# A change to a kernel

A Trainium2 kernel in raw Bass. Each change is traced through the code before it is run; then its result is given, and at the end why.

## The inputs

From the reference program:

~~~python
D_MODEL = 1024
BATCH = 1
SEQ = 256
DEPTH = 1
DEC_BATCH = 8
DEC_SEQ = 4
PAST_LEN = 2048
PAGE_SIZE = 128
RW_HEADS = 8
RW_HEAD_DIM = 64
RW_WIDTH = RW_HEADS * RW_HEAD_DIM
DECAY_LORA = 64
ICLR_LORA = 64
GATE_LORA = 128
RW_PROJ = 3 * RW_WIDTH + DECAY_LORA + ICLR_LORA + GATE_LORA
GN_EPS = 64e-5
CONV_WIDTH = D_MODEL - RW_WIDTH
CONV_GROUPS = 8
CONV_K = 31
LN_EPS = 1e-5
MIX_WIDTH = RW_WIDTH + CONV_WIDTH
IN_PROJ = RW_PROJ + 2 * CONV_WIDTH
N_MEM = 256
X_HEADS = 4
X_HEAD_DIM = D_MODEL // X_HEADS
ATTN_SCALE = X_HEAD_DIM ** -0.5
N_EXPERTS = 32
TOP_K = 4
D_EXPERT = D_MODEL
SWIGLU_LIMIT = 7.0
SWIGLU_ALPHA = 1.702
NORM_EPS = 1e-5
kernel_name = "hybrid_rwkv7_conformer_memxattn_moe_step"
~~~

The reference program's inputs, by name, type and shape:

~~~text
x_prompt: float32 [1, 256, 1024]
x_sample: float32 [8, 4, 1024]
mem_prompt: float32 [1, 256, 1024]
state_shift: float32 [1, 8, 1792]
state_wkv: float32 [1, 8, 8, 64, 64]
state_conv: float32 [1, 8, 30, 512]
cache_mem_k: float32 [1, 8, 256, 4, 256]
cache_mem_v: float32 [1, 8, 256, 4, 256]
g_mix: float32 [1, 1024]
w_in: float32 [1, 1024, 2816]
mu_shift: float32 [1, 1792]
w0: float32 [1, 512]
w_decay_up: float32 [1, 64, 512]
a0: float32 [1, 512]
w_iclr_up: float32 [1, 64, 512]
w_glora_up: float32 [1, 128, 512]
k_k: float32 [1, 512]
k_a: float32 [1, 512]
r_k: float32 [1, 8, 64]
gn_g: float32 [1, 512]
gn_b: float32 [1, 512]
dw_w: float32 [1, 31, 512]
dw_b: float32 [1, 512]
cln_g: float32 [1, 512]
cln_b: float32 [1, 512]
w_out: float32 [1, 1024, 1024]
g_xattn: float32 [1, 1024]
g_mem: float32 [1, 1024]
w_q: float32 [1, 1024, 1024]
w_mk: float32 [1, 1024, 1024]
w_mv: float32 [1, 1024, 1024]
w_o: float32 [1, 1024, 1024]
g_moe: float32 [1, 1024]
w_router: float32 [1, 1024, 32]
b_router: float32 [1, 32]
w_moe_gate: float32 [1, 32, 1024, 1024]
b_moe_gate: float32 [1, 32, 1024]
w_moe_up: float32 [1, 32, 1024, 1024]
b_moe_up: float32 [1, 32, 1024]
w_moe_down: float32 [1, 32, 1024, 1024]
b_moe_down: float32 [1, 32, 1024]
g_final: float32 [1024]
~~~

## The kernel

This version passes the check below. Parts that the changes do not touch are left out, as marked.

~~~python
from contextlib import ExitStack
import concourse.bass as bass
from concourse import mybir
F32 = mybir.dt.float32
I32 = mybir.dt.int32
ALU = mybir.AluOpType
ACT = mybir.ActivationFunctionType
AX = mybir.AxisListType
P = 128
D = 1024
KT = D // P
SEQ = 256
NB, NT = 8, 4
TOK = SEQ + NB * NT
TT = 3
TAIL = TOK - 2 * 128
NE, TOPK = 32, 4
CAP = 64
ROUNDS = -(-TOK // CAP)
PAIRS = NE // 2
# ... lines 21 to 31 stand in the diff
TAPS = 31
PEXT = 1 + SEQ + NB * (1 + NT)
EXT = TAPS - 1 + SEQ + NB * (TAPS - 1 + NT)
CH = 64
NC = 5
# ... lines 37 to 40 left out
LEVELS = (2, 4, 8, 16, 32)
TOKENS = (slice(0, 3 * CH), slice(3 * CH, SEQ + NB * NT))
SAMPLE_BANK = (6, 3, 4, 5)
LATE_TAPS = (17, 21, 25, 28, 31)
W_IN_ORDER = (14, 15, 18, 19, 16, 20, 17, 21, 12, 13, 4, 5, 6, 7, 0, 1, 2, 3, 8, 9, 10, 11)
# ... lines 46 to 52 stand in the diff
FRONT = ([("w_in", n, n % 2) for n in range(6)] + [("w_mk", n, n) for n in range(2)] + [("w_mv", n, n) for n in range(2)]
         + [("w_out", n, n) for n in range(2)] + [("w_q", n, 2 + n) for n in range(2)]
         + [("cache_k", n, (4 + n) % 6) for n in range(4)] + [("cache_v", n, 2 + n) for n in range(4)]
         + [("w_o", n, n) for n in range(2)])
FRONT_FILLS = [sum(f[2] == i for f in FRONT) for i in range(SLOTS)]
def front_fill(name, part):
    at = [f[:2] for f in FRONT].index((name, part))
    slot = FRONT[at][2]
    return slot, sum(f[2] == slot for f in FRONT[:at])
LOADS = 12 * PAIRS
def load_of(q, n, c):
    return 12 * q + 2 * n + c
# ... lines 65 to 71 stand in the diff
PER_ROUND = [len({asked(l) for l in range(LOADS) if slot_of(asked(l)) == i}) for i in range(SLOTS)]
OPENED = 6
def frees(n, c):
    return c == 0 or n in (0, 2)
USED = sum(frees(n, c) for n in range(6) for c in range(2))
def used_up_to(load):
    return OPENED + sum(frees(l % 12 // 2, l % 2) for l in range(load + 1))
# ... lines 79 to 85 left out
def stored(l, w, c, last=False):
# ... lines 87 to 92 left out
def build(nc, A, O):
    with ExitStack() as ctx:
        def sb(name, shape, dt=F32):
            return ctx.enter_context(nc.sbuf_tensor(name, shape, dt))
        def sem(name):
            return ctx.enter_context(nc.semaphore(name))
        def part(base, at, *dims):
            n = 1
            for d in dims:
                n *= d
            a = base[:, at:at + n]
            names = "abcd"[:len(dims)]
            if len(dims) == 1:
                return a
# ... lines 107 to 118 stand in the diff
                return ring[:, i * SLOT:(i + 1) * SLOT]
            at = (i - RING) * SLOT if i < 8 else SPARE + (i - 8) * SLOT
            return arena[:, at:at + SLOT]
# ... lines 122 to 128 stand in the diff
            return const[:, at:at + n]
        def V(name, c=0):
# ... lines 131 to 140 stand in the diff
        memT = part(arena, 2304, KT, MEM)
        QBp = part(arena, 0, NC - 1, CT, P)
        memK = part(arena, 4352, KT, MEM)
        memV = part(arena, 6400, 2, D)
# ... lines 145 to 150 left out
        QK = part(arena, 12984, NC, CT, 3 * CH)
# ... lines 152 to 156 left out
        shift_in = part(arena, 19384 + 1024, RW, NB)
# ... lines 158 to 163 left out
        probsT = part(arena, 15104, 2, 2, 4 * P)
        osam = part(arena, 17152, MEM)
        ssam = arena[:, 17408:17664]
        rs_mem = arena[:, 16536:16792]
# ... lines 168 to 196 stand in the diff
        others = part(const, 804, TT, NE + TOPK)
        dummy = eps[:, 2:3]
        dummy_ln = part(scratch, 13550, 1)
        sqsum = arena[:, 14336:14336 + TOK]
        mask = part(const, 912, TT, NE)
        comb = part(const, 1008, TT, NE + 2)
        pos = part(const, 1110, TT, NE + 2)
        esum = const[:, 1212:1215]
        ntop = const[:, 1215:1218]
        ssq = const[:, 1218:1221]
        sqx = part(arena, 10752, KT, TOK)
        rstd = ssq
        load = const[:, 1221:1222]
        sq_half = const[:, 1222:1226]
        sq_bias = const[:, 1226:1228]
        load_i = sb("load_i", [P, 1], I32)
        g_moe = vec[:, VEC["g_moe"]:VEC["g_moe"] + KT]
        before, iota = C("before"), C("iota")
# ... lines 215 to 257 left out
        psG, psU, psD, psT = (ps[:, b, :] for b in (4, 5, 6, 7))
# ... lines 259 to 262 left out
        NAMES = """x_in2 router_in wr_ready xsq down_done sum_ps x_in const_in mem_in lora_in shift_ld ext_ld sq_done log root kk_max h_done mem_h
# ... lines 264 to 272 left out
            ye_ready scat_done y_added comb_ready combT_ps combT_ready tail_ps piece0 piece1 piece2 out_ready out_sent round_pos dve_m""".split()
        S = {n: sem(n) for n in NAMES}
        slot_in = [sem(f"slot_in{i}") for i in range(SLOTS)]
# ... lines 276 to 279 left out
            def tell(name, ins, wait=True):
                ins.then_inc(S[name], 1)
                n[name] = n.get(name, 0) + 1
                if wait:
                    eng.wait_ge(S[name], n[name])
            return tell
        class Chain:
            def __init__(self, eng, s, base=0):
                self.eng, self.s, self.base, self.n = eng, s, base, 0
            def __call__(self, ins):
                ins.then_inc(self.s, 1)
                self.n += 1
# ... lines 292 to 297 stand in the diff
            sp.dma_start(xT[:, 4:, 0:TOK], A["xT"][:, 4:, :]).then_inc(S["x_in2"], 16)
            sp.dma_start(ring[:, D:2 * D], A["w_in"][0][:, D:2 * D]).then_inc(S["piece1"], 16)
            sp.dma_start(ring[:, 2 * D:SLOT], A["w_in"][0][:, 2 * D:]).then_inc(slot_in[0], 16)
            def fill(name, n, *waits):
# ... lines 302 to 304 left out
                src = A[name][n]
                dst = part(ring, i * SLOT, src.shape[1])
                sp.dma_start(dst, src).then_inc(slot_in[i], 16)
            sp.dma_start(memT, A["memT"]).then_inc(S["mem_in"], 16)
            sp.dma_start(shift_in, A["shift"]).then_inc(S["shift_ld"], 16)
            sp.dma_start(const[:, P:], A["const"][:, P:]).then_inc(S["const_in"], 16)
            fill("w_in", 1)
            sp.dma_start(lora_wa, A["lora_wa"]).then_inc(S["lora_in"], 16)
            sp.dma_start(lora_g, A["lora_g"]).then_inc(S["lora_in"], 16)
            for c in range(CT):
                sp.dma_start(ext[:, c, TAPS - 1 + SEQ:].rearrange("p (b t) -> p b t", b=NB)[:, :, 0:TAPS - 1],
                             A["conv"][:, c, :, :]).then_inc(S["ext_ld"], 16)
# ... lines 317 to 321 left out
            fill("w_mv", 1, ("mk_ps", 8))
            sp.wait_ge(S["z_ps"], 2 * NC - 1)
            sp.dma_start(S0s, A["states"]).then_inc(S["mem_in"], 16)
# ... lines 325 to 331 stand in the diff
            fill("cache_k", 0)
            sp.wait_ge(S["state_sent"], 16)
            fill("cache_k", 1)
            fill("cache_k", 2, ("wout_ps", 4))
# ... lines 336 to 349 stand in the diff
                    sp.dma_start(dst, A[name]).then_inc(S["ext_ld"], 16)
            def final_rows(r):
# ... lines 352 to 358 stand in the diff
                    sp.wait_ge(S["used"], r * (USED * PAIRS) + used_up_to(load))
                else:
                    sp.wait_ge(S["up_done" if n in (1, 3) else "down_done"], r * (2 * PAIRS) + (2 * q + 1 + (n in (3, 5))))
            def experts(r, q):
# ... lines 363 to 369 stand in the diff
                        sp.dma_start(whole_slot(i), w[e, :, :]).then_inc(slot_in[i], 16)
                        continue
                    for c in range(2):
                        load = load_of(q, n, c)
                        i = slot_of(load)
                        src = w[e, :, c * SLOT:(c + 1) * SLOT]
                        if opening and load in EARLY:
                            continue
                        if load < SLOTS:
# ... lines 379 to 394 stand in the diff
            RESULTS = [(O["y"][:, j, h * 512:(h + 1) * 512], y_out[j][:, h * 512:(h + 1) * 512]) for j in range(2) for h in range(2)]
            RESULTS.insert(2, (O["y_tail"], sq_tail))
            def results(r):
                for n, (dst, src) in enumerate(RESULTS):
                    sp.wait_ge(S["out_ready"], r * PARTS + n + 1)
                    sp.dma_start(dst, src).then_inc(S["out_sent"], 16)
            for q in range(PAIRS):
                experts(0, q)
            final_rows(0)
            sp.wait_ge(S["route_ready"], 2)
            n = sp.value_load(load_i[0:1, 0:1], min_val=0, max_val=TOK)
            results(0)
# ... lines 407 to 412 stand in the diff
                        results(r)
                        sp.wait_ge(S["out_sent"], r * (16 * PARTS) + 16 * PARTS)
                        sp.sem_inc(S["router_in"], 1)
            sp.wait_ge(S["out_sent"], 16 * PARTS)
# ... lines 417 to 419 left out
        def rounds(eng, step, closing, next_round=None):
            step(0, 0, 0, first=True)
            with eng.Fori(1, PAIRS - 1) as q:
# ... lines 423 to 425 left out
            step(0, PAIRS - 1, PAIRS - 1, last=True)
            closing(0)
            with eng.If(n > CAP):
                with eng.Fori(1, ROUNDS) as r:
                    with eng.If(n > r * CAP):
# ... lines 431 to 438 left out
        def _(pool):
# ... lines 440 to 453 left out
            pool.wait_ge(S["p_out"], 2 * RW)
# ... lines 455 to 457 left out
            pool.dma_start(O["shift"], shift_out[:, :, :]).then_inc(S["conv_sent"], 16)
# ... lines 459 to 488 left out
        def _(pe):
# ... lines 490 to 496 left out
            def linear(name, n, src, width, banks, done, first, reader, tiles=4, steps=None, after=None, raw=None, ready=None, between=None):
                i, f = front_fill(name, n)
                for m in range(tiles):
# ... lines 500 to 502 left out
                    elif m == raws:
                        pe.wait_ge(slot_in[i], 16 * (f + 1))
# ... lines 505 to 557 left out
            def mem_piece(i):
# ... lines 559 to 569 left out
                if first == 0:
                    pe.wait_ge(slot_in[slot_i], 16 * (f + 1))
# ... lines 572 to 647 left out
            def X(o, l, n, w, c):
                at = stored(l - 1, w, c)
# ... lines 650 to 653 left out
            for l, _ in enumerate(LEVELS):
# ... lines 655 to 658 left out
                for n in range(ns):
# ... lines 660 to 668 left out
                    for c in (order[0], order[2], order[1], order[3]):
                        at = order.index(c)
# ... lines 671 to 696 left out
            def inverse(o, n, c):
                at = stored(len(LEVELS) - 1 if n < NC - 1 else 0, 1, c, last=True)
# ... lines 699 to 731 left out
            def sample_w():
                take(7)
                heads(lambda c, h, o, *at: mm(ps[o, 7, c * CH:(c + 1) * CH], QK[o, LAST, c, 0:CH], Vtok[o, LAST, c, :])).then_inc(S["smp_ps"], 1)
# ... lines 735 to 744 left out
            def sample_u():
                take(7)
                heads(lambda c, h, o, *at: mm(ps[o, 7, c * CH:(c + 1) * CH], inverse(o, LAST, c), Wsam[o, c, :])).then_inc(S["smp_ps"], 1)
                readers[7] = [("smp_out", 3)]
            def sample_y():
                take(7)
                heads(lambda c, h, o, *at: mm(ps[o, 7, c * 32:(c + 1) * 32], Vtok[R[h], LAST, c, :], QK[R[h], LAST, c, CH:CH + 32], *at),
                      lambda c, h, o, *at: mm(ps[o, 7, c * 32:(c + 1) * 32], Usam[R[h], c, :], QB(LAST)[R[h], c, 0:32], *at)).then_inc(S["smp_ps"], 1)
# ... lines 753 to 764 left out
            def group_sums(n, late, x, bank):
                ts, per = TOKENS[late], 4 if late else 2
# ... lines 767 to 774 left out
            def group_mean(late):
                pe.wait_ge(S["y_out"], 4 if late else 3)
# ... lines 777 to 822 left out
            for n in range(NC - 1):
                was = S0T[n % 2]
                W, Y = (lambda o, c: ps[o, 0, c * CH:(c + 1) * CH]), (lambda o, c: ps[o, 2, c * CH:(c + 1) * CH])
                change = lambda o, c: ps[o, 3, c * CH:(c + 1) * CH]
                fresh = lambda c, h, o, *at: mm(W(o, c), QK[o, n, c, 0:CH], Vtok[o, n, c, :], *at)
                if n:
                    pe.wait_ge(S["s0_out"], n)
                    heads(fresh, lambda c, h, o, *at: mm(W(o, c), QR[o, c, n, 0:CH], was[o, c, :], *at)).then_inc(S["ws_ps"], 1)
                else:
                    heads(fresh).then_inc(S["ws_ps"], 1)
                beside_w(n)
                pe.wait_ge(S["ws_out"], n + 1)
                heads(lambda c, h, o, *at: mm(ps[o, 1, c * CH:(c + 1) * CH], inverse(o, n, c), Wsb[o, c, :])).then_inc(S["u_ps"], 1)
                beside_u(n)
                pe.wait_ge(S["u_out"], n + 1)
                heads(lambda c, h, o, *at: mm(change(o, c), QK[o, n, c, 2 * CH:], Vtok[o, n, c, :], *at),
                      lambda c, h, o, *at: mm(change(o, c), QB(n)[o, c, CH:], Usb[o, c, :], *at)).then_inc(S["st_ps"], 1)
                if n:
                    pe.wait_ge(S["y_out"], n)
                by_v = lambda c, h, o, *at: mm(Y(o, c), Vtok[o, n, c, :], QK[o, n, c, CH:2 * CH], *at)
                by_u = lambda c, h, o, *at: mm(Y(o, c), Usb[o, c, :], QB(n)[o, c, 0:CH], *at)
                if n:
                    heads(lambda c, h, o, *at: mm(Y(o, c), was[o, c, :], QR[o, c, n, CH:2 * CH], *at), by_v, by_u).then_inc(S["ys_ps"], 1)
# ... lines 846 to 849 left out
            def mixed(m, ks):
                i, f = front_fill("w_out", m // 4)
                pe.wait_ge(slot_in[i], 16 * (f + 1))
# ... lines 853 to 871 left out
            def x_squares():
                take(7)
                pe.wait_ge(S["h_done"], 3 * KT + 2)
                mm(ps[:, 7, 0:TOK], ones, xsq[:, 0, :]).then_inc(S["sum_ps"], 1)
# ... lines 876 to 888 left out
            for n in range(4):
                i, f = front_fill("cache_k", n)
                keys = part(ring, i * SLOT, 2, KT, MEM)
                pe.wait_ge(slot_in[i], 16 * (f + 1))
# ... lines 893 to 914 left out
            for m in range(2):
                last = nc.tensor.transpose(ps[:, 5, m * P:(m + 1) * P], ssam[:, m * P:(m + 1) * P], ident)
# ... lines 917 to 920 left out
            for n in range(4):
                i, f = front_fill("cache_v", n)
                vals = part(ring, i * SLOT, 2, 2, D)
                pe.wait_ge(slot_in[i], 16 * (f + 1))
# ... lines 925 to 931 left out
            for d in range(2):
                last = nc.tensor.transpose(ps[:, 7, d * P:(d + 1) * P], osam[:, d * P:(d + 1) * P], ident)
            last.then_inc(S["so_ps"], 1)
# ... lines 935 to 951 stand in the diff
                for j in range(2):
                    nc.tensor.matmul(psT[:, j * NE:(j + 1) * NE], logit_parts[:, j * P:(j + 1) * P], lane32, start=False, stop=True, skip_group_check=True)
                for d in range(2):
                    last = nc.tensor.matmul(psT[TAIL * d:TAIL * (d + 1), 2 * NE:3 * NE], logit_parts[:, SEQ:TOK], lane32,
                                            start=False, stop=True, skip_group_check=True)
                return last
            def square_sums(src, first, last):
                for j in range(2):
                    nc.tensor.matmul(psT[:, TT * NE + j:TT * NE + j + 1], src[:, j * P:(j + 1) * P], ones[:, 0:1],
                                     start=(first and j == 0), stop=last, skip_group_check=True)
                for d in range(4):
                    nc.tensor.matmul(psT[TAIL * d:TAIL * (d + 1), TT * NE + 2:TT * NE + 3], src[:, SEQ:TOK], ones[:, 0:1],
                                     start=False, stop=last, skip_group_check=True)
# ... lines 965 to 974 left out
            for j in range(2):
                for k in range(KT):
                    last = nc.tensor.matmul(psY_of[j][:, k * P:(k + 1) * P], xT[:, k, j * P:(j + 1) * P], ident,
                                            start=(k % 4 == 0), stop=True, skip_group_check=True)
                last.then_inc(S["xt_done"], 1)
            for k in range(4):
                for d in range(2):
                    last = mm(psU[TAIL * d:TAIL * (d + 1), k * P:(k + 1) * P], xT[:, 4 * d + k, SEQ:TOK], ident)
# ... lines 983 to 985 left out
            ranks = psG[:, 0:TT * NE].rearrange("p (j e) -> p j e", e=NE)
            nc.tensor.matmul(ranks[:, 0:2, :], before, mask[:, 0:2, :], start=True, stop=False, skip_group_check=True)
            nc.tensor.matmul(ranks[:, 1:3, :], ones, mask[:, 0, :].unsqueeze(1).broadcast_to([P, 2, NE]), start=False, stop=False, skip_group_check=True)
            nc.tensor.matmul(ranks[:, 2, :], ones, mask[:, 1, :], start=False, stop=False, skip_group_check=True)
# ... lines 990 to 996 stand in the diff
                    if pieces and k % 4 < 3:
                        pe.wait_ge(S[LAST_ROWS[k // 4][k % 4]], r * 16 + (48 if k == 2 else 32))
                    elif whole and k == 0 or not whole and k % 4 == 0 or pieces and k % 4 == 3:
                        come = slot_of(asked(load))
# ... lines 1001 to 1008 stand in the diff
                    if opening and n == 0 or k % 4 == 3 and frees(n, k // 4):
                        last.then_inc(S["used"], 1)
                if done and k == KT - 1:
                    last.then_inc(S[done], 1)
            def biases(p):
                for out, b, o in ((psG, b_gate, slice(0, NE)), (psU, b_up, slice(NE, 2 * NE))):
                    for h in range(2):
                        last = nc.tensor.matmul(out[AT[h], :], one_e[o, p, :], b[:, h * 512:(h + 1) * 512],
                                                start=(out is psU), stop=(out is psG), skip_group_check=True)
# ... lines 1018 to 1024 stand in the diff
                    last = nc.tensor.transpose(to[:, j * P:(j + 1) * P], wpick[:, j, p, :, :].rearrange("t a c -> t (a c)"), ident)
                last.then_inc(S["wpickT_done"], 1)
            def dispatch(to, halves=False):
                for k in range(4):
                    for d in range(2):
                        o = slice(TAIL * d, TAIL * (d + 1))
                        nc.tensor.matmul(to[:, (4 * d + k) * P:(4 * d + k + 1) * P], h_tail[o, k * P:(k + 1) * P], pick[o, 2, :, :],
                                         start=(k == 0), stop=False, skip_group_check=True)
                for k in range(KT):
                    for j in range(2):
                        last = nc.tensor.matmul(to[:, k * P:(k + 1) * P], h_tok[:, j, k * P:(k + 1) * P], pick[:, j, :, :],
                                                start=False, stop=(j == 1), skip_group_check=True)
# ... lines 1037 to 1042 left out
            def tail_and_load():
                pe.wait_ge(S["xe_ready"], 3)
                pe.wait_ge(S["htok_ready"], 4)
                for k in range(2):
                    for d in range(4):
                        last = mm(psD[TAIL * d:TAIL * (d + 1), k * P:(k + 1) * P], x_tail[:, 2 * d + k, :], ident)
                last.then_inc(S["xt_done"], 1)
                for i in range(TT):
                    last = mm(psT[:, 0:NE], first32 if i == 2 else ones, mask[:, i, :], i == 0, i == TT - 1)
                last.then_inc(S["pos_ps"], 1)
            def next_round(r):
                pe.wait_ge(S["y_added"], r * PAIRS + 1)
                pe.wait_ge(S["out_ready"], r * PARTS)
                pe.wait_ge(S["pick_ready"], r * PICKED + 2)
                dispatch(psDT)
            def scatter(s, biased=False):
                pe.wait_ge(S["gT_ready"], 2 * s + 2)
                pe.wait_ge(S["ye_ready"], 3 * s + 3)
# ... lines 1061 to 1067 stand in the diff
                        last = nc.tensor.matmul(psD[TAIL * d:TAIL * (d + 1), 0:256], combT[:, SEQ:TOK], b_down[:, 256 * d:256 * (d + 1)],
                                                start=False, stop=True, skip_group_check=True)
                last.then_inc(S["scat_done"], 1)
                scatter_tile(0, biased)
# ... lines 1072 to 1078 stand in the diff
                    last.then_inc(S["scat_done"], 1)
            def step(r, q, s):
                first, last = q == 0, q == PAIRS - 1
                def multiply(out, lhs, n, ks, fresh, done=None, swap=False):
                    product(out, lhs, r, q, n, ks, fresh, done, swap)
                def in_xe(p):
                    return lambda k: xe[:, k, p, :]
                def in_hT(p):
                    return lambda k: hexT[p][:, k % 4, k // 4, :]
                opening = isinstance(s, int) and first
                biased = isinstance(s, int) and q == BIASED
                half, rest = range(KT // 2), range(KT // 2, KT)
                if opening:
# ... lines 1092 to 1095 left out
                if not first:
                    scatter(s - 1, biased=biased)
                if opening:
                    tail_and_load()
                    pe.wait_ge(S["ext_ld"], 64 + 16 * 3)
# ... lines 1101 to 1109 left out
                pe.wait_ge(S["hid_ready"], 2 * s + 1)
# ... lines 1111 to 1120 left out
                if opening:
# ... lines 1122 to 1125 left out
                    mm(psG[2 * NE:3 * NE, SEQ:TOK], comb[0:TAIL, 2, 0:NE], ident[0:TAIL, 0:TAIL]).then_inc(S["combT_ps"], 1)
                pe.wait_ge(S["gT_ready"], 2 * s + 2)
                multiply(psD, in_hT(0), 4, half, True)
                pe.wait_ge(S["hid_ready"], 2 * s + 2)
# ... lines 1130 to 1159 left out
        def _(act):
            a = nc.scalar
            tell = counted(act)
            def copy(out, in_, scale=1.0):
                return a.activation(out, in_, ACT.Copy, scale=scale)
            act.wait_ge(S["pool_i"], 3)
            a.activation(dummy, eps[:, 0:1], ACT.Ln)
            act.wait_ge(S["x_in"], 16)
# ... lines 1168 to 1258 left out
            def group_square(late):
                ts = TOKENS[late]
# ... lines 1261 to 1314 left out
            for m in range(KT):
                act.wait_ge(S["xres2"], m + 1)
                tell("xsq", a.activation(sqx[:, m, 0:TOK], xT[:, m, 0:TOK], ACT.Square), False)
# ... lines 1318 to 1320 left out
            a.activation(rstd, psT[:, TT * NE:TT * NE + TT], ACT.Sqrt, scale=1.0 / D, bias=eps[:, 0:1]).then_inc(S["root"], 1)
            act.wait_ge(S["root"], 9)
            for j in range(2):
                act.wait_ge(S["xt_done"], j + 1)
                copy(h_tok[:, j, :], (psX, psY)[j], rstd[:, j:j + 1]).then_inc(S["htok_ready"], 1)
            act.wait_ge(S["xt_done"], 3)
            copy(h_tail, psU[0:2 * TAIL, :], rstd[0:2 * TAIL, 2:3]).then_inc(S["htok_ready"], 1)
            act.wait_ge(S["max_done"], 1)
            for j in range(TT):
                rows = slice(0, P if j < 2 else 2 * TAIL)
# ... lines 1331 to 1336 stand in the diff
                    act.wait_ge(S["g_ready"], 2 * s + p + 1)
                    nc.scalar.activation(sig, gmin, ACT.Sigmoid, scale=1.702).then_inc(S["sig_ready"], 1)
                    act.wait_ge(S["hT_done"], 2 * s + p + 1)
                    copy(hexT[p].rearrange("p a b c -> p (a b c)"), psT).then_inc(S["hT_ready"], 1)
# ... lines 1341 to 1347 stand in the diff
                    copy(combT, psG[2 * NE:3 * NE, 0:TOK]).then_inc(S["combT_ready"], 1)
                if last:
                    a.activation(dummy, eps[:, 0:1], ACT.Sqrt)
                act.wait_ge(S["down_done"], 2 * s + 1)
                copy(ye[0][0:CAP], psD[0:CAP])
                copy(ye[1][CAP:P], psD[CAP:P]).then_inc(S["ye_ready"], 1)
                act.wait_ge(S["down_done"], 2 * s + 2)
                copy(ye[0][CAP:P], psT[CAP:P]).then_inc(S["ye_ready"], 1)
            def closing(r):
                end = r * PAIRS + PAIRS
                unread = (arena[:, 22328:22584], sig, arena[:, 16640:17152], arena[:, 17152:17664], arena[:, 22584:23096])
                def square(n, x, total):
                    if n == 0:
                        act.wait_ge(S["y_added"], end + 1)
                    else:
                        act.wait_ge(S["scat_done"], (end - 1) * PARTS + n + 1)
                    a.activation(unread[n], x, ACT.Square, accum_out=total).then_inc(S["ssq_done"], 1)
                def root(out, total, bias):
                    a.activation(out, total, ACT.Sqrt, scale=1.0 / D, bias=bias).then_inc(S["root"], 1)
                square(0, y_tail, ssq[:, 2:3])
                for j in range(2):
                    square(2 * j + 1, psY_of[j][:, 0:512], sq_half[:, 2 * j:2 * j + 1])
                    act.wait_ge(S["ssq_done"], r * 7 + 3 * j + 2)
                    a.activation(sq_bias[:, j:j + 1], sq_half[:, 2 * j:2 * j + 1], ACT.Identity, scale=1.0 / D, bias=eps[:, 0:1]).then_inc(S["ssq_done"], 1)
# ... lines 1372 to 1374 left out
                    square(2 * j + 2, psY_of[j][:, 512:D], sq_half[:, 2 * j + 1:2 * j + 2])
# ... lines 1376 to 1379 left out
        def _(dve):
            v = nc.vector
            tell = counted(dve)
            def tt(out, x, y, op):
                return v.tensor_tensor(out, x, y, op)
# ... lines 1385 to 1389 left out
            dve.wait_ge(S["x_in"], 16)
# ... lines 1391 to 1472 left out
            dve.wait_ge(S["ext_ld"], 64)
# ... lines 1474 to 1557 left out
                tell("y_out", v.tensor_copy(yT[:, :, n * CH:(n + 1) * CH], ps[:, 2, 0:256].rearrange("p (c t) -> p c t", c=CT)), False)
# ... lines 1559 to 1576 left out
            def centre(late, src):
                ts = TOKENS[late]
# ... lines 1579 to 1581 left out
            def scaled(late):
                ts = TOKENS[late]
# ... lines 1584 to 1623 left out
            dve.wait_ge(S["y_out"], 3)
# ... lines 1625 to 1648 left out
            for m in range(KT):
                dve.wait_ge(S["wout_ps"], m + 1)
                tell("xres", tt(xT[:, m, 0:TOK], xT[:, m, 0:TOK], ps[:, m, 0:TOK], ADD))
                tell("h_done", v.tensor_scalar(hT[:, m, :], xT[:, m, 0:TOK], V("g_x", m), None, MUL), False)
# ... lines 1653 to 1657 left out
            for m in range(KT):
                dve.wait_ge(S["q_ps"], m + 1)
                tell("q_out", tt(q_of(m), ps[:, m, 0:TOK], rs[:, :], MUL), False)
            dve.wait_ge(S["q_out"], KT)
            alone = part(arena, 10752, KT, NB, 36)
# ... lines 1663 to 1670 stand in the diff
                link(v.tensor_reduce(amax[:, us], ps[:, 2 * half_:2 * half_ + 2, :].rearrange("p h (t m) -> p (h t) m", t=2), AX.X, ALU.max))
                tell("s_max", v.tensor_scalar(amax[:, us], amax[:, us], -1.0 / 16, None, MUL), False)
            for half_ in range(2):
                us = slice(4 * half_, 4 * half_ + 4)
# ... lines 1675 to 1697 left out
            v.tensor_copy(logit_parts, psD[:, 0:TOK]).then_inc(S["sq_done"], 1)
# ... lines 1699 to 1720 left out
            dve.wait_ge(S["pos_ps"], 1)
# ... lines 1722 to 1741 left out
            def turn_first(r):
                dve.wait_ge(S["disp_done"], r * PAIRS + 1)
                for p in range(2):
                    nc.vector.tensor_tensor(xe[:, :, p, :], psDT.rearrange("p (k a t) -> p k a t", k=KT, a=2)[:, :, p, :],
                                            g_moe.unsqueeze(2).broadcast_to([P, KT, CAP]), ALU.mult).then_inc(S["xe_ready"], 1)
            def turn_xe(done):
                dve.wait_ge(S["disp_done"], done)
                nc.vector.tensor_tensor(xe.rearrange("p k a c -> p k (a c)"), psGU.rearrange("p (k t) -> p k t", k=KT),
                                        g_moe.unsqueeze(2).broadcast_to([P, KT, 2 * CAP]), ALU.mult).then_inc(S["xe_ready"], 1)
            def turn_first_by_banks():
                whole = psDT.rearrange("p (k a t) -> p k a t", k=KT, a=2)
# ... lines 1753 to 1756 left out
                turn(slice(0, 4), 0).then_inc(S["xe_ready"], 1)
                dve.wait_ge(S["disp_done"], 1)
                turn(slice(4, KT), 0).then_inc(S["xe_ready"], 1)
                turn(slice(0, KT), 1).then_inc(S["xe_ready"], 1)
            def largest_load():
                dve.wait_ge(S["pos_ps"], 2)
                v.tensor_reduce(load, psT[:, 0:NE], AX.X, ALU.max).then_inc(S["route_ready"], 1)
                dve.wait_ge(S["route_ready"], 1)
                v.tensor_copy(load_i[:, :], load).then_inc(S["route_ready"], 1)
# ... lines 1766 to 1770 left out
            def next_round(r):
                dve.wait_ge(S["y_added"], r * PAIRS + 1)
                dve.wait_ge(S["out_sent"], r * (16 * PARTS))
                nc.vector.tensor_scalar(pos[:, :, 0:NE], pos[:, :, 0:NE], -float(CAP), None, ALU.add).then_inc(S["round_pos"], 1)
# ... lines 1775 to 1780 left out
            def add_up(s):
                dve.wait_ge(S["scat_done"], s * PARTS + 1)
                nc.vector.tensor_tensor(y_tail, y_tail, psD[:, 0:256], ALU.add).then_inc(S["y_added"], 1)
            def step(r, q, s, first=False, last=False):
                link = Chain(dve, S["dve_m"], r * per_round + (base + q * (PICKS + LINKS)))
                for p in range(2):
                    ins = nc.vector.tensor_copy(one_e[:, p, :], lane32[0:2 * NE, bass.ds(2 * q + p, 1)].broadcast_to([2 * NE, CAP]))
                ins.then_inc(S["one_ready"], 1)
                def gate(p):
                    dve.wait_ge(S["gate_done"], 2 * s + p + 1)
                    nc.vector.tensor_scalar(gmin, psG, 7.0, None, ALU.min).then_inc(S["g_ready"], 1)
# ... lines 1792 to 1801 stand in the diff
                if isinstance(s, int) and first:
                    largest_load()
                swiglu(0)
# ... lines 1805 to 1813 left out
                if not last:
                    turn_xe(r * PAIRS + (q + 2))
                dve.wait_ge(S["down_done"], 2 * s + 2)
                v.tensor_copy(ye[1][0:CAP], psT[0:CAP]).then_inc(S["ye_ready"], 1)
                if last:
# ... lines 1819 to 1825 stand in the diff
                    for h in range(1 if j == 2 else 2):
                        at = slice(h * 512, h * 512 + 512) if j < 2 else slice(0, 256)
                        stt(out[:, at], y_[:, at], ssq[:, j:j + 1], g_[:, at], MUL, MUL).then_inc(S["out_ready"], 1)
            rounds(dve, step, closing, next_round)
def constants():
    import numpy as np
    c = np.zeros((P, CONSTW), np.float32)
    def put(name, a):
        at, n = CONST[name]
        c[:, at:at + n] = a
    p = np.arange(P)[:, None]
    t = np.arange(P)[None, :]
    put("ident", p == t)
    put("ones", 1)
    put("before", p < t)
    put("mean64", (p // CH == t // CH) / CH)
    put("iota", np.arange(CAP)[None, :] + 1)
    put("istack", p % CH == np.arange(CH)[None, :])
# ... lines 1844 to 1856 left out
def kernel(**inputs):
# ... lines 1858 to 1868 left out
    xT = np.concatenate([a["x_prompt"][0], a["x_sample"].reshape(-1, D)]).T.reshape(KT, P, TOK).transpose(1, 0, 2)
# ... lines 1870 to 1872 left out
    vec = np.concatenate([cols(a[n][0]) for n in ("g_mix", "g_mem", "g_xattn", "g_moe", "mu_shift", "w0", "a0", "k_k", "k_a")]
# ... lines 1874 to 1894 left out
    A, feed = {}, {}
    for k, v in arr.items():
        v = np.ascontiguousarray(v)
        feed["in_" + k] = v
        A[k] = nc.dram_tensor("in_" + k, v.shape, F32, kind="ExternalInput").ap()
# ... lines 1900 to 1906 left out
    y_tail = r["out_y_tail"].reshape(4, TAIL, 256).transpose(1, 0, 2)
    shift = r["out_shift"].transpose(2, 1, 0).reshape(1 + NB, RW * P)
    rows = r["out_conv"].transpose(2, 1, 0).reshape(EXT - SEQ, CT * P)
    conv = np.concatenate([rows[None, :TAPS - 1], rows[TAPS - 1:].reshape(NB, TAPS - 1 + NT, CT * P)[:, NT:]])
    sp = r["out_state_p"].reshape(2, CH, CT, CH).transpose(2, 0, 3, 1).reshape(1, 2 * CT, CH, CH)
# ... lines 1912 to 1916 left out
~~~

## The check

Each version is built for the chip and then run in the instruction-level simulator with its race detector on. The run must end, and the outputs must be finite and agree with the reference within bounds. A version can fail by a data race, a semaphore race, a deadlock, NaN or inf, wrong values, a read of memory that it has not written, or a refusal by the build. The simulator fills memory that was never written with NaN and refuses most reads of bytes that still belong to an earlier tile.

## Change 1, to the kernel above

~~~diff
--- before.py
+++ after.py
@@ -21,11 +21,12 @@
 PARTS = 5
 PICKED = PAIRS + 2
 TURNED = PAIRS + 1
-SLOTS = 10
-TURN = (2, 3, 4, 5, 6, 7, 8, 9, 0, 1)
+SLOTS = 11
+TURN = (2, 3, 4, 5, 6, 7, 8, 9, 10, 0, 1)
+APART = (5, 7)
 WHOLE = range(2, PAIRS - 1)
 BIASED = 6
-EARLY = (6, 7)
+EARLY = (7, 8)
 RING = 6
 RW = 14
 CT = 4
@@ -46,7 +47,7 @@
 VEC = dict(g_mix=0, g_mem=8, g_x=16, g_moe=24, mu=32, w0=46, a0=50, k_k=54, k_a=58, r_k=62, gn_g=66, gn_b=70,
            dw_b=74, cln_g=78, cln_b=82, dw_w=86)
 VECW = 86 + CT * TAPS
-CONST = dict(ones=(0, 128), ident=(128, 128), before=(256, 128), mean64=(384, 128), iota=(512, 64), istack=(576, 64),
+CONST = dict(ones=(0, 128), ident=(128, 128), before=(256, 128), mean64=(384, 128), istack=(512, 64), iota=(576, 64),
              causal=(640, 128), causal_s=(768, 128), levels=(896, 6 * 64), of_sample=(1280, 8), not_sample=(1288, 8),
              before32=(1300, 128), first32=(1428, 128), lane32=(1556, 32))
 CONSTW = 1588
@@ -65,7 +66,8 @@
 def slot_of(load):
     return TURN[load % SLOTS]
 def asked(load):
-    return load | 1 if load // 12 in WHOLE else load
+    low, high = slot_of(load & ~1), slot_of(load | 1)
+    return load | 1 if load // 12 in WHOLE and high == low + 1 and low not in APART else load
 def landings(load):
     i = slot_of(load)
     return len({asked(l) for l in range(load + 1) if slot_of(asked(l)) == i})
@@ -107,12 +109,13 @@
             return a.rearrange(f"p ({' '.join(names)}) -> p {' '.join(names)}", **dict(zip(names, dims)))
         SLOT = 4 * D
         SPARE = 27096 - (SLOTS - 8) * SLOT
+        misc = sb("misc", [P, 672])
         ring = sb("ring", [P, RING * SLOT])
         scratch = ring[:, 2 * SLOT:]
         arena = sb("arena", [P, 27096])
         xT = sb("xT", [P, KT, TT * P])
         const = sb("const", [P, CONSTW])
-        vec = sb("vec", [P, VECW])
+        vec = misc[:, 0:VECW]
         slot = [part(ring, i * SLOT, KT, 512) for i in range(RING)]
         def weights(i):
             if i < RING:
@@ -122,7 +125,7 @@
         def whole_slot(i):
             if i < RING:
                 return ring[:, (i - 1) * SLOT:(i + 1) * SLOT]
-            at = 0 if i < 8 else SPARE
+            at = 0 if i < 8 else SPARE + (i - 9) * SLOT
             return arena[:, at:at + 2 * SLOT]
         def C(name):
             at, n = CONST[name]
@@ -131,10 +134,10 @@
             return vec[:, VEC[name] + c:VEC[name] + c + 1]
         ident, ones, mean64, istack = C("ident"), C("ones"), C("mean64"), C("istack")
         eps = sb("eps", [P, 3])
-        rs = sb("rs", [P, TOK])
-        PC = sb("PC", [P, CT, NC - 1])
-        PCs = sb("PCs", [P, CT, NB])
-        shift_out = sb("shift_out", [P, RW, 1 + NB])
+        rs = misc[:, 210:210 + TOK]
+        PC = part(misc, 498, CT, NC - 1)
+        PCs = part(misc, 514, CT, NB)
+        shift_out = part(misc, 546, RW, 1 + NB)
         amax = const[:, 1230:1239]
         asum = const[:, 1240:1249]
         hT = part(arena, 0, KT, TOK)
@@ -168,29 +171,29 @@
         mem_sq = part(arena, 4352, KT, MEM)
         x_sum = part(arena, 18104, 2, TOK)
         taps_of = [part(arena, at, NB, NT, TAPS) for at in (15544, 16824)]
-        y_tail = arena[:, 8192:8448]
-        sq_tail = arena[:, 10496:10752]
-        gf_row = ring[:, 4 * SLOT:4 * SLOT + D]
+        y_tail = const[:, 1300:1556]
+        sq_tail = arena[:, SPARE + D + 256:SPARE + D + 512]
+        gf_row = arena[:, SPARE:SPARE + D]
         b_gate = arena[0:NE, 13056:14080]
         b_up = arena[NE:2 * NE, 13056:14080]
         b_down = arena[2 * NE:3 * NE, 13056:14080]
-        gf_tail = ring[:, 4 * SLOT + D:4 * SLOT + D + 256]
+        gf_tail = arena[:, SPARE + D:SPARE + D + 256]
         h_tail = arena[0:2 * TAIL, 14080:14592]
-        h_tok = part(arena, 14592, 2, D)
-        hexT = (part(arena, 16640, 4, 2, CAP), part(arena, 17152, 4, 2, CAP))
-        gT = part(arena, 17664, 2, TOK)
-        x_tail = part(arena, 17664, KT, TAIL)
-        logit_parts = arena[:, 16640:16640 + TOK]
-        combT = arena[2 * NE:3 * NE, 18240:18528]
-        one_e = part(arena, 12928, 2, CAP)[0:2 * NE]
-        pick = part(arena, 10752, TT, 2, CAP)
-        wpick = part(arena, 11136, TT, 2, 2, CAP)
-        ye = (arena[:, 11904:12416], arena[:, 12416:12928])
+        h_tok = part(arena, 8960, 2, D)
+        hexT = (part(arena, 11008, 4, 2, CAP), part(arena, 11520, 4, 2, CAP))
+        x_tail = part(arena, 12032, KT, TAIL)
+        logit_parts = rs
+        combT = arena[2 * NE:3 * NE, 14080:14080 + TOK]
+        one_e = part(misc, 32, 2, CAP)[0:2 * NE]
+        pick = part(misc, 210, TT, 2, CAP)
+        wpick = part(arena, 8192, TT, 2, 2, CAP)
+        ye = (arena[:, 12032:12544], arena[:, 12544:13056])
         after_x = xT[:, :, :].rearrange("p k t -> p (k t)")
         xe = part(after_x, 0, KT, 2, CAP)
-        gmin, sig, ug, hid = (after_x[:, at:at + 512] for at in (1024, 1536, 2048, 2560))
-        y_out = (after_x[:, 2048:3072], after_x[:, 0:1024])
-        w_r = part(arena, 18528, KT, NE)
+        gmin, sig, ug = (after_x[:, at:at + 512] for at in (1024, 1536, 2048))
+        gT = (after_x[:, 2560:2560 + TOK], const[:, 256:256 + TOK])
+        y_out = (arena[:, SPARE + 2 * SLOT:SPARE + 2 * SLOT + D], after_x[:, 0:1024])
+        w_r = (part(const, 780, KT // 2, NE), part(const, 384, KT // 2, NE))
         b_r = const[:, 640:672]
         logit = part(const, 672, TT, NE + TOPK)
         top8 = part(const, 780, TT, 8)
@@ -292,6 +295,7 @@
                 self.eng.wait_ge(self.s, self.base + self.n)
         @block.sync
         def _(sp):
+            MATRICES = ((A["w_gate"], 0), (A["w_up"], 0), (A["w_gate"], 1), (A["w_up"], 1), (A["w_down"], 0), (A["w_down"], 1))
             sp.dma_start(xT[:, 0:4, 0:TOK], A["xT"][:, 0:4, :]).then_inc(S["x_in"], 16)
             sp.dma_start(vec[:, :], A["vec"]).then_inc(S["piece2"], 16)
             sp.dma_start(ring[:, 0:D], A["w_in"][0][:, 0:D]).then_inc(S["piece0"], 16)
@@ -325,7 +329,8 @@
             fill("w_out", 0, ("mv_ps", 2))
             fill("w_out", 1, ("mv_ps", 4))
             sp.wait_ge(S["mix_done"], 2)
-            sp.dma_start(w_r, A["w_router"]).then_inc(S["router_in"], 16)
+            for c in range(2):
+                sp.dma_start(w_r[c], A["w_router"][:, 4 * c:4 * c + 4, :]).then_inc(S["router_in"], 16)
             sp.dma_start(b_r, A["b_router"].broadcast_to([P, NE])).then_inc(S["router_in"], 16)
             fill("w_q", 0, ("sd_ps", CT))
             fill("w_q", 1, ("osent", 16 * 3))
@@ -336,14 +341,14 @@
             fill("cache_k", 3, ("wout_ps", 8))
             for load in EARLY:
                 i = slot_of(load)
-                sp.dma_start(weights(i), (A["w_gate"], A["w_up"])[load // 2 % 2][load // 4, :, load % 2 * SLOT:(load % 2 + 1) * SLOT]).then_inc(slot_in[i], 16)
+                w, p = MATRICES[load // 2]
+                sp.dma_start(weights(i), w[p, :, load % 2 * SLOT:(load % 2 + 1) * SLOT]).then_inc(slot_in[i], 16)
             fill("cache_v", 0, ("q_ps", 4))
             fill("cache_v", 1, ("q_ps", 8))
             fill("cache_v", 2, ("sk_ps", 1))
             fill("cache_v", 3, ("sk_ps", 2))
             fill("w_o", 0, ("sk_ps", 3))
             fill("w_o", 1, ("sk_ps", 4))
-            MATRICES = ((A["w_gate"], 0), (A["w_up"], 0), (A["w_gate"], 1), (A["w_up"], 1), (A["w_down"], 0), (A["w_down"], 1))
             last_front = [("wo_ps", 4), ("wo_ps", 8)] + [("sv_ps", n + 1) for n in range(4)] + [("sv_ps", 4), ("o_out", XH)]
             def small():
                 for dst, name in ((b_gate, "b_gate"), (b_up, "b_up"), (b_down, "b_down")):
@@ -352,7 +357,8 @@
                 sp.wait_ge(S["used"], r * (USED * PAIRS) + used_up_to(load_of(PAIRS - 1, 1, 0)))
                 sp.dma_start(gf_row, A["g_final_row"].broadcast_to([P, D])).then_inc(S["ext_ld"], 16)
                 for d in range(4):
-                    sp.dma_start(gf_tail[TAIL * d:TAIL * (d + 1)], A["g_final_row"][:, 256 * d:256 * (d + 1)].broadcast_to([TAIL, 256])).then_inc(S["ext_ld"], 16)
+                    for rows in ([slice(8 * i, 8 * i + 8) for i in range(4)] if d == 0 else [slice(TAIL * d, TAIL * (d + 1))]):
+                        sp.dma_start(gf_tail[rows], A["g_final_row"][:, 256 * d:256 * (d + 1)].broadcast_to([rows.stop - rows.start, 256])).then_inc(S["ext_ld"], 16)
             def wait_used(r, load):
                 q, n, c = load // 12, load % 12 // 2, load % 2
                 if frees(n, c):
@@ -363,7 +369,7 @@
                 opening, last = isinstance(r, int) and q == 0, q == PAIRS - 1
                 for n, (w, p) in enumerate(MATRICES):
                     e = 2 * q + p
-                    if q in WHOLE:
+                    if asked(load_of(q, n, 0)) == load_of(q, n, 1):
                         load = load_of(q, n, 1)
                         i = slot_of(load)
                         wait_used(r, load - SLOTS)
@@ -379,16 +385,16 @@
                             if opening and i < len(last_front):
                                 name, val = last_front[i]
                                 sp.wait_ge(S[name], val)
-                        elif not (opening and n == 5):
+                        elif not opening:
                             wait_used(r, load - SLOTS)
                         if opening and i == RING:
                             small()
                         if last and n == 5:
                             for k in range(4):
                                 sp.dma_start(weights(i)[:, k * D:(k + 1) * D], src[:, k * D:(k + 1) * D]).then_inc(S[LAST_ROWS[c][k]] if k < 3 else slot_in[i], 16)
-                        elif opening and n == 5:
+                        elif opening and load >= SLOTS:
                             for k in range(4):
-                                sp.wait_ge(S["used"], 4 * c + k + 1)
+                                sp.wait_ge(S["used"], 4 * (load - SLOTS) + k + 1)
                                 sp.dma_start(weights(i)[:, k * D:(k + 1) * D], src[:, k * D:(k + 1) * D]).then_inc(S["x_in"] if k < 3 else slot_in[i], 16)
                         else:
                             sp.dma_start(weights(i), src).then_inc(slot_in[i], 16)
@@ -407,6 +413,7 @@
             with sp.If(n > CAP):
                 with sp.Fori(1, ROUNDS) as r:
                     with sp.If(n > r * CAP):
+                        sp.wait_ge(S["out_sent"], r * (16 * PARTS))
                         for q in range(PAIRS):
                             experts(r, q)
                         final_rows(r)
@@ -935,17 +942,17 @@
             attended(3)
             pe.wait_ge(S["o_out"], 3)
             pe.wait_ge(S["oT_out"], 1)
-            pe.wait_ge(S["router_in"], 32)
-            pe.wait_ge(S["wr_ready"], 1)
+            pe.wait_ge(S["router_in"], 48)
+            pe.wait_ge(S["wr_ready"], 2)
             def route(ks, fresh):
                 for i, k in enumerate(ks):
                     pe.wait_ge(S["xres2"], k + 1)
-                    nc.tensor.matmul(psD[NE * i:NE * (i + 1), 0:TOK], w_r[:, k, :], xT[:, k, 0:TOK], start=fresh, stop=False, skip_group_check=True)
+                    nc.tensor.matmul(psD[NE * i:NE * (i + 1), 0:TOK], w_r[k // 4][:, k % 4, :], xT[:, k, 0:TOK], start=fresh, stop=False, skip_group_check=True)
             def route_last(k):
                 pe.wait_ge(S["xres2"], k + 1)
                 for i in range(4):
                     ts = slice(i * TOK // 4, (i + 1) * TOK // 4)
-                    last = nc.tensor.matmul(psD[NE * i:NE * (i + 1), ts], w_r[:, k, :], xT[:, k, ts], start=False, stop=True, skip_group_check=True)
+                    last = nc.tensor.matmul(psD[NE * i:NE * (i + 1), ts], w_r[k // 4][:, k % 4, :], xT[:, k, ts], start=False, stop=True, skip_group_check=True)
                 last.then_inc(S["sum_ps"], 1)
             def logits():
                 pe.wait_ge(S["sq_done"], 9 + KT)
@@ -990,7 +997,8 @@
             nc.tensor.matmul(ranks[:, 2, :], before32, mask[:, 2, :], start=False, stop=True, skip_group_check=True).then_inc(S["pos_ps"], 1)
             AT = (slice(0, CAP), slice(CAP, P))
             def product(out, lhs, r, q, n, ks, fresh, done=None, swap=False):
-                opening, pieces, whole = isinstance(r, int) and q == 0, q == PAIRS - 1 and n == 5, q in WHOLE
+                opening, pieces = isinstance(r, int) and q == 0, q == PAIRS - 1 and n == 5
+                whole = asked(load_of(q, n, 0)) == load_of(q, n, 1)
                 for k in ks:
                     load = load_of(q, n, k // 4)
                     i = slot_of(load)
@@ -1001,8 +1009,8 @@
                         pe.wait_ge(slot_in[come], r * (16 * PER_ROUND[come]) + 16 * (FRONT_FILLS[come] + landings(asked(load))))
                     if opening and n == 0 and k == 4:
                         pe.wait_ge(S["xe_ready"], 2)
-                    if opening and n == 5 and k == 0:
-                        pe.wait_ge(S["x_in"], 16 + 6 * 16)
+                    if opening and load >= SLOTS and k % 4 == 0:
+                        pe.wait_ge(S["x_in"], 16 + 3 * 16 * (load - SLOTS + 1))
                     for h in range(2):
                         last = nc.tensor.matmul(out[AT[h ^ swap], :], lhs(k), part(weights(i), 0, 4, D)[:, k % 4, h * 512:(h + 1) * 512],
                                                 start=(fresh and k == 0), stop=(k == KT - 1), skip_group_check=True)
@@ -1018,7 +1026,7 @@
                 last.then_inc(S["gate_done"], 1)
             def turn_hid(p):
                 for j in range(4):
-                    last = nc.tensor.transpose(psT[:, j * P:(j + 1) * P], hid[:, j * P:(j + 1) * P], ident)
+                    last = nc.tensor.transpose(psT[:, j * P:(j + 1) * P], ug[:, j * P:(j + 1) * P], ident)
                 last.then_inc(S["hT_done"], 1)
             def turn_wpick(to, p):
                 for j in range(TT):
@@ -1061,7 +1069,7 @@
                 if biased:
                     pe.wait_ge(S["combT_ready"], 1)
                 for d in range(4):
-                    last = nc.tensor.matmul(psD[TAIL * d:TAIL * (d + 1), 0:256], gT[:, d // 2, SEQ:TOK], ye[d // 2][:, d % 2 * 256:(d % 2 + 1) * 256],
+                    last = nc.tensor.matmul(psD[TAIL * d:TAIL * (d + 1), 0:256], gT[d // 2][:, SEQ:TOK], ye[d // 2][:, d % 2 * 256:(d % 2 + 1) * 256],
                                             start=True, stop=not biased, skip_group_check=True)
                 if biased:
                     for d in range(4):
@@ -1072,7 +1080,7 @@
             def scatter_tile(j, biased=False):
                 for h in range(2):
                     out = psY_of[j][:, h * 512:(h + 1) * 512]
-                    last = nc.tensor.matmul(out, gT[:, h, j * P:(j + 1) * P], ye[h], start=False, stop=not biased, skip_group_check=True)
+                    last = nc.tensor.matmul(out, gT[h][:, j * P:(j + 1) * P], ye[h], start=False, stop=not biased, skip_group_check=True)
                     if biased:
                         last = nc.tensor.matmul(out, combT[:, j * P:(j + 1) * P], b_down[:, h * 512:(h + 1) * 512],
                                                 start=False, stop=True, skip_group_check=True)
@@ -1331,6 +1339,7 @@
                 nc.scalar.activation(comb[rows, j, 0:NE], logit[rows, j, 0:NE], ACT.Exp, bias=ntop[rows, j:j + 1]).then_inc(S["exp_done"], 1)
             copy(x_tail, xT[:, :, SEQ:TOK]).then_inc(S["htok_ready"], 1)
             act.wait_ge(S["xt_done"], 5)
+            act.wait_ge(S["pos_ps"], 2)
             copy(y_tail, psD[:, 0:256]).then_inc(S["y_added"], 1)
             def step(r, q, s, first=False, last=False):
                 def gated(p):
@@ -1341,7 +1350,7 @@
                 gated(0)
                 for p in range(2):
                     act.wait_ge(S["wpickT_done"], 2 * s + p + 1)
-                    copy(gT[:, p, :], (psD, psT)[p][:, 0:TOK]).then_inc(S["gT_ready"], 1)
+                    copy(gT[p], (psD, psT)[p][:, 0:TOK]).then_inc(S["gT_ready"], 1)
                 gated(1)
                 if isinstance(s, int) and first:
                     act.wait_ge(S["combT_ps"], 1)
@@ -1663,8 +1672,9 @@
             v.tensor_copy(alone[:, 0:KT - 1, :, 0:NT], q_low[:, :, SEQ:TOK].rearrange("p k (b t) -> p k b t", b=NB))
             tell("q_out", v.tensor_copy(alone[:, KT - 1, :, 0:NT], q_last[:, SEQ:TOK].rearrange("p (b t) -> p b t", b=NB)), False)
             link(v.memset(arena[:, 0:2 * XH * 288], 0.0))
-            dve.wait_ge(S["router_in"], 32)
-            tell("wr_ready", tt(w_r, w_r, g_moe.unsqueeze(2).broadcast_to([P, KT, NE]), MUL), False)
+            dve.wait_ge(S["router_in"], 48)
+            for c in range(2):
+                tell("wr_ready", tt(w_r[c], w_r[c], g_moe[:, 4 * c:4 * c + 4].unsqueeze(2).broadcast_to([P, 4, NE]), MUL), False)
             for half_ in range(2):
                 us = slice(4 * half_, 4 * half_ + 4)
                 dve.wait_ge(S["s_ps"], half_ + 1)
@@ -1792,10 +1802,12 @@
                 def swiglu(p):
                     dve.wait_ge(S["g_ready"], 2 * s + p + 1)
                     dve.wait_ge(S["up_done"], 2 * s + p + 1)
+                    if not (isinstance(s, int) and 2 * s + p == 0):
+                        dve.wait_ge(S["hT_done"], 2 * s + p)
                     link(nc.vector.tensor_scalar(ug, psU, 7.0, -7.0, ALU.min, ALU.max))
                     link(nc.vector.scalar_tensor_tensor(ug, ug, 1.0, gmin, ALU.add, ALU.mult))
                     dve.wait_ge(S["sig_ready"], 2 * s + p + 1)
-                    nc.vector.tensor_tensor(hid, ug, sig, ALU.mult).then_inc(S["hid_ready"], 1)
+                    nc.vector.tensor_tensor(ug, ug, sig, ALU.mult).then_inc(S["hid_ready"], 1)
                 if not first:
                     add_up(s - 1)
                 gate(0)
@@ -1819,7 +1831,7 @@
                     add_up(s)
             def closing(r):
                 link = Chain(dve, S["dve_m"], r * per_round + (base + (PAIRS - 1) * PICKS + PAIRS * LINKS))
-                dve.wait_ge(S["ext_ld"], r * (16 * 5) + (64 + 16 * 8))
+                dve.wait_ge(S["ext_ld"], r * (16 * 8) + (64 + 16 * 11))
                 for n, (j, y_, g_, out) in enumerate(((0, psX, gf_row, y_out[0]), (2, y_tail, gf_tail, sq_tail), (1, psY, gf_row, y_out[1]))):
                     dve.wait_ge(S["root"], r * 3 + (n + 10))
                     link(v.reciprocal(ssq[:, j:j + 1], ssq[:, j:j + 1]))
~~~

### Trace

1. The hunks in order.
- SLOTS goes to 11, TURN gains slot 10, APART is new, EARLY becomes loads 7 and 8.
- CONST: istack and iota swap places.
- `asked`: pairing now depends on slot adjacency.
- `misc` (672 columns) takes in vec, rs, PC, PCs and shift_out.
- `whole_slot`: slots from 9 up.
- y_tail, sq_tail, gf_row, gf_tail, h_tok, hexT, gT, x_tail, logit_parts, combT, one_e, pick, wpick, ye, y_out and w_r get new places; hid is dropped for ug.
- SP: MATRICES moved up, router load in two parts, early loads through MATRICES, gf_tail in more DMAs, `asked` test for pairs, opening pieces, an `out_sent` wait per later round.
- PE: router_in 48, wr_ready 2, w_r and gT indexing, x_in count, transposes of ug.
- ACT: `pos_ps` wait before y_tail, gT copies.
- DVE: wr_ready twice, hT_done wait, in-place product, ext_ld count.

2. Space. misc holds 210 + 288 + 16 + 32 + 126 = 672 columns, exactly the sum of the five tensors it replaces. VECW = 86 + 4·31 = 210, rs 210..498, PC 498..514, PCs 514..546, shift_out 546..672. The total does not grow.

3. Slots. SPARE = 27096 − 3·4096 = 14808, so slot 8 is 14808..18904, slot 9 is 18904..23000, slot 10 is 23000..27096. Slots 6 and 7 stay at 0..8192. EARLY loads 7 and 8 sit in slots 9 and 10, the same columns as slots 8 and 9 before. Their sources: MATRICES[3] is w_up of expert 1, half 1; MATRICES[4] is w_down of expert 0, half 0. Both agree with `load_of`.

4. Pairs. Neighbours (6,7): `at = 0`. (8,9): SPARE. (9,10): SPARE + SLOT. (1,2): ring from slot 1 to the end of slot 2. (5,6) and (7,8) are excluded by APART, and (10,0) by `high == low + 1`. The pairing is sound. `landings`, PER_ROUND and the PE's `whole` all go through `asked`, so the counts follow.

5. Is load 6 into slot 8 guarded? `if opening and i < len(last_front)` has 8 entries, so slot 8 gets no wait of its own. SP issues it after load 5 (slot 7), which waits `("o_out", XH)`, and load 4 waits `sv_ps` 4. probsT and osam lie at 15104..17408. The transposes of osam precede `attended(3)` on the PE, and matmuls complete in program order, so a fourth o_out that comes from `attended(3)` covers them. The o_out increments are left out; nothing printed contradicts this.

6. Opening wrap. Only load 11 is ≥ 11: slot 2, n = 5, c = 1. It waits used 1..4, one before each piece, and the first three pieces raise x_in: 16 + 48, the value the PE expects. Closed.

7. ext_ld: three biases, one gf_row and 4 + 3 tail DMAs make 11, and 8 per later round. DVE's `64 + 16 * 11` and `r * (16 * 8)` agree. gf_row waits used_up_to load 182; 182 mod 11 = 6, which is slot 8, its home.

8. Const overlays. y_tail 1300..1556 covers before32 and first32; the new `act.wait_ge(S["pos_ps"], 2)` follows the last first32 matmul. gT[1] at 256..544 covers before, mean64 and half of istack; `before` is read only for the ranks, before pos_ps 1. iota at 576 survives for later rounds, and `constants` places by name. w_r[0] at 780..908 shares top8's and others' columns, written after the logits. Whether mix_done 2 lies behind the last mean64 and levels reads is in left-out lines.

9. Arena 8192..14592: wpick to 8960, h_tok to 11008, hexT to 12032, ye to 13056, biases to 14080, h_tail (partitions 0..63) and combT (64..95) above. h_tok overlaps sqx at 10752, but its ACT copies follow root 9, computed from psT's sums of squares. x_tail shares ye's place; `tail_and_load` reads it before any ye copy of the first step. pick at misc 210..594 overlays 48 columns of shift_out; the wait between its DMA and pick's writer is left out. one_e starts at 32, just past g_moe's 24..32.

10. ug in place. For 2s+p ≥ 1 DVE waits `hT_done` 2s+p, so the PE has transposed the previous product before ug is overwritten. The PE's transpose needs hid_ready of that earlier product, not of the new one, so no cycle arises. Register s takes the wait branch from the loop on.

11. Next, y_out[0]: `arena[:, SPARE + 2 * SLOT:SPARE + 2 * SLOT + D]` = 23000..24024, in slot 10. The last load there is 184 (184 mod 11 = 8), read long before the final scatter, and next-round loads now wait out_sent. What else writes those columns during closing? ACT's untouched line: `unread = (arena[:, 22328:22584], sig, arena[:, 16640:17152], arena[:, 17152:17664], arena[:, 22584:23096])`. The last entry runs to 23096, crossing 23000. It overlaps y_out[0] in 23000..23096, all 128 partitions. Entries 2 and 3 lie in slot 8 above sq_tail's end at 16344, clear of it.

12. Are these two writes ordered? ACT writes entry 4 in `square(2 * j + 2, psY_of[j][:, 512:D], ...)` with j = 1, whose own wait is only on scat_done. DVE writes y_out[0] in closing's first trip, after root r·3 + 10, with `stt(out[:, at], ...)`; h = 0 covers 23000..23512. The order `(0, psX), (2, y_tail), (1, psY)`, each with its own root count, shows that root 10 belongs to tile 0, which needs only squares 1 and 2. Square 4 feeds tile 1's root, number 12. So DVE may write y_out[0] after root 10 while ACT is still at square 4. ACT has no printed wait on DVE's out_ready, and DVE's only link to ACT there is root 10.

13. Could an order be hidden? Lines 1372-1374 and 1376-1379 are left out. If tile 0's root were issued after square 4, the pair would be ordered; the j loop and the root numbering by tile speak against it. Before the change y_out[0] was in after_x, so this scratch had no partner; the move creates the conflict. The results DMA of y_out[0] reads the same columns and also has no order with square 4.

14. The `router_in` signal in later rounds counts on from a higher base; no printed line waits for it there, so nothing is claimed.

15. Weighing: counts, slots and the in-place product hold. The found fault is the 96-column overlap of ACT's discarded squares (22584..23096) with DVE's y_out[0] (23000..24024). It stands in round 0 on every input, and a race detector reports it whatever the timing; a wrong output value would depend on which write lands last. Unseen places (shift_out under pick, mean64 under w_r) could only add further races. The forecast is a data race in the closing.

Verdict before the run: it fails with a data race (chance of passing: 9 in 100).

### Result

The version failed with a data race.

~~~text
RaceCondition: Single-core race (core 0)
WRITE(arena) without proper synchronization with prior op WRITE(arena) which is DVE instruction #765, but this WRITE is only synchronized with DVE instructions through #763.
Prior Instruction I-10795 : DVE TensorScalarPtr wait:S[dve_m]>=109 out=[dt.float32@arena_set+23000:[[27096, 128], [1, 512]]] in=[dt.float32@ps_set:[[4096, 128], [1, 512]], dt.float32@const_set+1218:[[1588, 128], [1, 1]], dt.float32@arena_set+14808:[[27096, 128], [1, 512]]] op0=AluOpType.mult reverse0=False op1=AluOpType.mult reverse1=False apply_transpose=False is_tensor_scalar_addr=False is_scalar_tensor_tensor=True is_tensor_tensor_scan=False negate_second_output=False  update:S[out_ready]++1
Current Instruction I-9610 : ACT Activation wait:S[scat_done]>=80 out=[dt.float32@arena_set+22584:[[27096, 128], [1, 512]], dt.float32@const_set+1225:[[1588, 128], [1, 1]]] in=[dt.float32@ps_set+1536:[[4096, 128], [1, 512]], 0, 1, 0] func=ActivationFunctionType.Square  update:S[ssq_done]++1
~~~

## Trying a fix

Steps 11 and 12 found this fault. DVE's prior write starts at arena 23000, which is `y_out[0]`; ACT's current write at 22584 is the last `unread` entry, ending at 23096. The discarded squares need other columns; 17664..18176, beside entry 3, are idle in the closing.

~~~diff
--- before.py
+++ after.py
@@ -1365,5 +1365,5 @@
             def closing(r):
                 end = r * PAIRS + PAIRS
-                unread = (arena[:, 22328:22584], sig, arena[:, 16640:17152], arena[:, 17152:17664], arena[:, 22584:23096])
+                unread = (arena[:, 22328:22584], sig, arena[:, 16640:17152], arena[:, 17152:17664], arena[:, 17664:18176])
                 def square(n, x, total):
                     if n == 0:
~~~

The new columns lie in slot 8 (14808..18904), above `sq_tail`, which ends at 16344, and clear of entries 2 and 3. Load 182, the last there, is read before the final scatter, and a later round's loads wait for `out_sent`, which follows this square through root 12. No count or space total changes. The remaining risk is a race that the first one hid, such as `pick` over `shift_out`, or a user in left-out lines. Chance of passing: 80 in 100.

The patched version passed the check.

The run confirms that moving the last `unread` entry ends the reported race, and it shows no race at 17664..18176, though the patched version was not run on a chip. The fault is cured: the two writes share no bytes, no wait is added, and `y_out[0]` stays where the change put it. Nothing of the change is given up.

## Why change 1 failed

The rule that decides the case is the detector's: two engines' accesses to the same bytes, at least one of them a write, need an order between them; here both are writes. Before the change `y_out[0]` was `after_x[:, 2048:3072]`, outside the arena, so the discarded squares met no partner.

On a chip the harm is real: the Trainium skill's architecture page calls unsynchronised access to the same memory by independent engines a hazard. A late square could replace output values before or while the result DMA reads them (not run).

The trace in hindsight. Steps 11 and 12 decided it, and they hold. The doubt in step 13, whether left-out lines order tile 0's root after square 4, is settled by the message: ACT was not synchronised with the reported DVE write.

Step 5 (the `o_out` increments), step 8 ("`before` is read only for the ranks", and what `mix_done` 2 follows), step 9 (`pick` over `shift_out`) and step 10 (which waits stand before the transposes) rested on left-out lines. The patched version keeps all of this, and its pass shows no race or deadlock there in the simulator. Step 14 concerns only later rounds. No printed line waits for `router_in` there, and whether the checked run entered a later round is not printed either, so the pass does not settle that step. Step 13's further conflict with the result DMA goes with the same repair.

To carry over. When a buffer is moved into a region, compare its new column range with every hard-coded scratch range there, including write-only scratch whose contents are discarded, and check what orders the two accesses wherever at least one is a write.
